# A change to a kernel

A Trainium2 kernel in raw Bass. Each change is traced through the code before it is run; then its result is given, and at the end why.

## The inputs

From the reference program:

~~~python
D_MODEL = 1024
BATCH = 1
SEQ = 512
DEPTH = 1
DEC_BATCH = 8
DEC_SEQ = 4
PAST_LEN = 4096
PAGE_SIZE = 128
HG_HEADS = 8
HG_DK = 128
HG_DV = 128
HG_WIDTH = HG_HEADS * HG_DK
HG_CHUNK = 64
SC_WIDTH = 1024
CONV_W = 3
N_GROUPS = 4
EXPERTS_PER_GROUP = 8
N_EXPERTS = N_GROUPS * EXPERTS_PER_GROUP
TOP_K = 2
D_EXPERT = 256
PLE_DIM = 256
EPS = 1e-6
IN_SIZES = (HG_WIDTH, HG_WIDTH, HG_WIDTH, HG_WIDTH, SC_WIDTH, SC_WIDTH, SC_WIDTH, D_MODEL, D_MODEL)
IN_COLS = 4 * HG_WIDTH + 3 * SC_WIDTH + 2 * D_MODEL
kernel_name = 'hgrn2_shortconv_hiermoe_ple_decode_step'
_drawn_inputs = setup_inputs
def setup_inputs(seed: int = 0) -> dict:
    key = jax.random.key(seed)
    ks = jax.random.split(key, 32)
    nrm = lambda k, shape, s=1.0: jax.random.normal(k, shape, jnp.float32) * s
    gain = lambda k, shape: 1.0 + 0.01 * jax.random.normal(k, shape, jnp.float32)
    return {
        'x_prompt': nrm(ks[0], (BATCH, SEQ, D_MODEL)),
        'x_sample': nrm(ks[1], (DEC_BATCH, DEC_SEQ, D_MODEL)),
        'state_hgrn': nrm(ks[2], (DEPTH, DEC_BATCH, HG_HEADS, HG_DK, HG_DV), 0.5),
        'state_conv': nrm(ks[3], (DEPTH, DEC_BATCH, CONV_W - 1, SC_WIDTH)),
        'p_prompt': nrm(ks[4], (DEPTH, BATCH, SEQ, PLE_DIM)),
        'p_sample': nrm(ks[5], (DEPTH, DEC_BATCH, DEC_SEQ, PLE_DIM)),
        'g_mix': gain(ks[6], (DEPTH, D_MODEL)),
        'w_in': nrm(ks[7], (DEPTH, D_MODEL, IN_COLS), D_MODEL ** -0.5),
        'hg_lower': nrm(ks[8], (DEPTH, HG_WIDTH)),
        'g_hg_out': gain(ks[9], (DEPTH, HG_WIDTH)),
        'w_br_a': nrm(ks[10], (DEPTH, HG_WIDTH, D_MODEL), HG_WIDTH ** -0.5),
        'w_conv': nrm(ks[11], (DEPTH, CONV_W, SC_WIDTH), CONV_W ** -0.5),
        'w_br_b': nrm(ks[12], (DEPTH, SC_WIDTH, D_MODEL), SC_WIDTH ** -0.5),
        'w_out': nrm(ks[13], (DEPTH, D_MODEL, D_MODEL), D_MODEL ** -0.5),
        'g_ffn': gain(ks[14], (DEPTH, D_MODEL)),
        'w_router_group': nrm(ks[15], (DEPTH, D_MODEL, N_GROUPS), D_MODEL ** -0.5),
        'b_router_group': nrm(ks[16], (DEPTH, N_GROUPS), 0.01),
        'w_router_expert': nrm(ks[17], (DEPTH, D_MODEL, N_EXPERTS), D_MODEL ** -0.5),
        'b_router_expert': nrm(ks[18], (DEPTH, N_EXPERTS), 0.01),
        'w_gate': nrm(ks[19], (DEPTH, N_EXPERTS, D_MODEL, D_EXPERT), D_MODEL ** -0.5),
        'w_up': nrm(ks[20], (DEPTH, N_EXPERTS, D_MODEL, D_EXPERT), D_MODEL ** -0.5),
        'w_down': nrm(ks[21], (DEPTH, N_EXPERTS, D_EXPERT, D_MODEL), D_EXPERT ** -0.5),
        'g_ple': gain(ks[22], (DEPTH, D_MODEL)),
        'w_ple_gate': nrm(ks[23], (DEPTH, D_MODEL, D_MODEL), D_MODEL ** -0.5),
        'w_ple_proj': nrm(ks[24], (DEPTH, PLE_DIM, D_MODEL), PLE_DIM ** -0.5),
        'g_final': gain(ks[25], (D_MODEL,)),
    }
def setup_inputs(seed=0):
    import zlib
    import numpy as np
    out = dict(_drawn_inputs(seed))
    spreads = {}
    factors = {'g_hg_out': 21.247,
     'b_router_expert': 9.715,
     'g_ple': 64.0,
     'g_final': 31.052,
     'g_ffn': 5.115,
     'b_router_group': 8.0}
    for name, (base, spread) in spreads.items():
        noise = np.random.default_rng([zlib.crc32(name.encode()), seed]).standard_normal(out[name].shape)
        drawn = base * np.exp(spread * noise) if base else spread * noise
        out[name] = __import__('jax').numpy.asarray(drawn.astype(out[name].dtype))
    for name, factor in factors.items():
        out[name] = (out[name] * factor).astype(out[name].dtype)
    return out
~~~

## The kernel

This version passes the check below. Parts that the changes do not touch are left out, as marked.

~~~python
from contextlib import ExitStack
import numpy as np
import concourse.bass as bass
from concourse import mybir
F32 = mybir.dt.float32
I32 = mybir.dt.int32
U32 = mybir.dt.uint32
U8 = mybir.dt.uint8
ALU = mybir.AluOpType
ACT = mybir.ActivationFunctionType
AX = mybir.AxisListType
P = 128
D = 1024
# ... lines 14 to 17 left out
T = TP + TS
HF = T // 2
TOK = [128, 128, 128, 128, TS]
NT = len(TOK)
# ... lines 22 to 25 left out
NE, NG, EG = 32, 4, 8
# ... lines 27 to 29 left out
CAP = 64
# ... lines 31 to 33 left out
FREE = 4096
# ... lines 35 to 87 left out
def layer(nc, a, o):
# ... lines 89 to 152 left out
    with ExitStack() as ctx:
        def sb(name, shape, dt=F32):
            return ctx.enter_context(nc.sbuf_tensor(name, shape, dt))
        def sem(name):
            return ctx.enter_context(nc.semaphore(name))
        W = sb("weights", [P, 2, KT, 512])
        arena = sb("arena", [P, sum(s for _, s in MIX)])
# ... lines 160 to 186 left out
        S = R["S"].rearrange("p (c d) -> p c d", c=NC)
# ... lines 188 to 235 left out
        xg = [area(at, D), area(R["C@"], D)]
# ... lines 237 to 239 left out
        SL = area(EB[2] + 6144 + D + 512, NT * 2 * CAP).rearrange("p (t k s) -> p t k s", t=NT, k=2)
        RV = area(R["C@"] + NT * PLE + 2 * T, NT * 2 * 4 * NE).rearrange("p (t k j e) -> p t k j e", t=NT, k=2, j=4)
        assert EB[2] + 6144 + D + 512 + NT * 2 * CAP <= R["C@"]
# ... lines 243 to 246 left out
        tb = area(at, NE * 4).bitcast(I32).rearrange("p (e c) -> p e c", e=NE)
# ... lines 248 to 264 left out
        before = area(at + 456, 2 * NE).rearrange("p (k e) -> p k e", k=2)
        at += 456 + 2 * NE
        iota64 = area(at, CAP)
        vl = area(at + CAP, NT * 8).rearrange("p (t k j) -> p t k j", t=NT, k=2)
        at += CAP + NT * 8
# ... lines 270 to 272 left out
        yo = [x[UP:UP + CAP] for x in xg]
# ... lines 274 to 284 left out
        ps = ctx.enter_context(nc.psum_tensor("ps", [P, 8, 512], F32))
        x1_dram = nc.dram_tensor("token_rows", [T, D], F32).ap()
# ... lines 287 to 340 left out
        def rstd(v, link, sums, r):
            u = nw[0:r.shape[0], 0:r.shape[1]]
            link(v.tensor_scalar(sums, sums, -0.5 / D, -0.5 * EPS, ALU.mult, ALU.add))
            link(v.tensor_scalar(r.bitcast(I32), sums.bitcast(I32), -0.5, float(0x5F3759DF - (1 << 30) - (1 << 22)), ALU.mult, ALU.add))
            for _ in range(3):
# ... lines 346 to 350 left out
                link(v.scalar_tensor_tensor(r, u, 1.5, r, ALU.add, ALU.mult))
# ... lines 352 to 374 left out
        def load_gate_up(sp, e):
            sp.dma_start(wg[e % 6], a["w_gate"][0, e].rearrange("(p k) n -> p k n", k=KT)).then_inc(gu_loaded[e % 6], 16)
            sp.dma_start(wu[e % 6], a["w_up"][0, e].rearrange("(p k) n -> p k n", k=KT)).then_inc(gu_loaded[e % 6], 16)
        def load_down(sp, e):
            sp.dma_start(wdn[e % 6], a["w_down"][0, e].rearrange("(p k) n -> p k n", k=2)).then_inc(dn_loaded[e % 6], 16)
        with nc.Block() as block:
            @block.sync
            def _(sp):
# ... lines 383 to 402 left out
                for i, (kind, x) in enumerate(ev):
                    while n_chunk[0] < len(chunks) and first_use[n_chunk[0] - 2] == i:
                        load_chunk()
                    if (kind, x) == ("cvout", 0):
                        for key in (("o", 7), ("os", 7), ("si", 7, 0), ("si", 7, 1)):
                            full(sp, key)
                        load_gate_up(sp, 0)
                        load_down(sp, 0)
# ... lines 411 to 449 left out
            def _(pool):
# ... lines 451 to 454 left out
                def weight_sums(n):
# ... lines 456 to 459 left out
                    for i, (role, x, y, op) in enumerate((("P5", A21, A22, ALU.add), ("P6", SW[:, 0], A11, ALU.subtract),
# ... lines 461 to 473 left out
                def link(ins):
                    ins.then_inc(act_step, 1)
                    act.wait_ge(act_step, step.next())
# ... lines 477 to 588 left out
            def _(dve):
                v = nc.vector
                step, a2d_n = Count(), Count()
                def link(ins):
                    ins.then_inc(dve_step, 1)
                    dve.wait_ge(dve_step, step.next())
                def from_act():
                    dve.wait_ge(a2d, a2d_n.next())
                def sigmoid(x):
                    return v.tensor_scalar(x, x, 0.5, 0.5, ALU.mult, ALU.add)
# ... lines 599 to 611 left out
                def add_up(kind, p, role):
# ... lines 613 to 616 left out
                    if role == "P2":
                        taken(dve, ("P1", kind, p))
                        v.tensor_tensor(lo0, ps[:, b, 0:HF], E[:, 0, :], ALU.add).then_inc(freed, 1)
                    elif role == "P6":
                        v.tensor_tensor(hi1, ps[:, b, 0:HF], E[:, 0, :], ALU.add).then_inc(freed, 1)
                        taken(dve, ("P6", kind, p))
                    elif role == "P5":
                        taken(dve, ("P5", kind, p))
                        link(v.tensor_tensor(hi0, hi1, E[:, 1, :], ALU.add))
                    elif role == "P3":
                        v.tensor_tensor(hi0, ps[:, b, 0:HF], hi0, ALU.add).then_inc(freed, 1)
                    elif role == "P7":
                        v.tensor_tensor(lo1, ps[:, b, 0:HF], hi1, ALU.add).then_inc(freed, 1)
                        taken(dve, ("P7", kind, p))
                        v.tensor_tensor(hi1, lo1, E[:, 1, :], ALU.add).then_inc(quad_done, 1)
                    elif role == "P4":
                        dve.wait_ge(quad_done, pair_no[kind, p] + 1)
                        v.tensor_tensor(lo1, ps[:, b, 0:HF], lo1, ALU.add).then_inc(freed, 1)
# ... lines 635 to 639 left out
                for kind, x in ev:
# ... lines 641 to 674 left out
                    elif kind == "gates":
# ... lines 676 to 687 left out
                        for h in range(GH):
                            for c in range(NC):
                                s = slice(c * P, c * P + P)
                                v.tensor_tensor_scan(cum[:, h, s], ones[:, :], qc[:, h, s], 0.0, ALU.mult,
                                                     ALU.add).then_inc(dve_step, 1)
                                step.next()
                            v.tensor_tensor_scan(cum[:, h, TP:T], keep[:, :], qc[:, h, TP:T], 0.0, ALU.mult,
                                                 ALU.add).then_inc(dve_step, 1)
# ... lines 696 to 781 left out
                    elif kind == "stA":
# ... lines 783 to 790 left out
                        for c in range(1, NC):
                            ins = v.scalar_tensor_tensor(S[:, c, :], S[:, c - 1, :], El[:, h, c:c + 1],
                                                         ps[:, b, c * P:c * P + P], ALU.mult, ALU.add)
# ... lines 794 to 801 left out
                    elif kind == "stD":
# ... lines 803 to 806 left out
                        for i in range(2):
                            b, freed = full(dve, ("si", x, i))
                            y = S0[:, s, 4 * i:4 * i + 4, :]
                            v.tensor_tensor(y, y, ps[:, b, :].rearrange("p (b d) -> p b d", b=4), ALU.add).then_inc(freed, 1)
# ... lines 811 to 823 left out
                    elif kind == "conv":
# ... lines 825 to 832 left out
                        for i in (1, 2):
                            link(v.scalar_tensor_tensor(cv, u[:, i:i + TP], w[i], cv, ALU.mult, ALU.add))
                            link(v.scalar_tensor_tensor(cvs, us[:, :, i:i + TB], w[i], cvs, ALU.mult, ALU.add))
# ... lines 836 to 869 left out
                    elif kind == "ya":
                        pair_done(kind, x)
                        for j in (2 * x, 2 * x + 1):
                            y = tmp[:, j % 2, :]
                            link(v.tensor_tensor(y, y, GA[:, j, :], ALU.mult))
                            link(v.tensor_tensor(m[:, j, :], m[:, j, :], y, ALU.add))
# ... lines 876 to 968 left out
                    elif kind == "diag":
                        for h in range(GH):
                            b = empty(("diag", x, h))
                            for c in range(NC):
                                ins = mm(ps[:, b, P * c:P * c + P], X[:, h, c * P:c * P + P], Q[:, h, c * P:c * P + P],
                                         start=True, stop=True)
                            ins.then_inc(bank_ready[b], 1)
                        b = empty(("diags", x))
                        for h in range(GH):
                            ins = mm(ps[0:TS, b, h * TS:h * TS + TS], X[:, h, TP:T], Q[:, h, TP:T], start=True, stop=True)
                        ins.then_inc(bank_ready[b], 1)
                    elif kind == "stA":
                        g, h = x // 4, x % 4
                        if h == 0:
                            after_banks(pe, [("kT", g, i) for i in range(GH)] + [("kTs", g)])
                            for t in range(NT):
                                taken(pe, ("v", (g, t)))
                        b = empty(("inc", x))
                        for c in range(NC):
                            ins = mm(ps[:, b, c * P:c * P + P], ktT[:, h, c, :], V[:, c, h * P:h * P + P], start=True, stop=True)
                        ins.then_inc(bank_ready[b], 1)
                    elif kind == "stB":
                        g, h, s = x // 4, x % 4, x % 2
                        if h == 0:
                            after_banks(pe, [("diag", g, i) for i in range(GH)] + [("diags", g)])
                        after_banks(pe, [("inc", x)])
                        b = empty(("o", x))
                        hv = slice(h * P, h * P + P)
                        for c in range(NC):
                            cc = slice(c * P, c * P + P)
                            ins = mm(ps[:, b, cc], V[:, c, hv], A[:, h, cc], start=True, stop=(c == 0))
                            if c:
                                ins = mm(ps[:, b, cc], S[:, c - 1, :], qc[:, h, cc], start=False, stop=True)
                        ins.then_inc(bank_ready[b], 1)
                    elif kind == "stC":
                        g, h, s = x // 4, x % 4, x % 2
                        hv = slice(h * P, h * P + P)
                        b = empty(("os", x))
                        pe.wait_ge(s0_loaded[s], 16 * (x // 2 + 1))
                        mm(ps[:, b, 0:TS], V[0:TS, 4, hv], A[0:TS, h, TP:T], start=True, stop=False)
                        for r in range(NB):
                            ins = mm(ps[:, b, r * TB:r * TB + TB], S0[:, s, r, :], qc[:, h, TP + r * TB:TP + r * TB + TB],
                                     start=False, stop=(r == NB - 1))
                        ins.then_inc(bank_ready[b], 1)
                    elif kind == "stD":
                        h = x % 4
                        pe.wait_ge(vb_ready, x + 1)
                        for i in range(2):
                            b = empty(("si", x, i))
                            mm(ps[:, b, :], ktTs[0:TS, h, :], Vb[0:TS, 4 * i:4 * i + 4, :].rearrange("p b d -> p (b d)"),
                               start=True, stop=True).then_inc(bank_ready[b], 1)
                    elif kind == "stat":
                        from_dve()
                        if x == 1:
                            pe.wait_ge(tails_ready, 1)
                        for s in range(2):
                            b = empty(("stat", x, s))
                            mm(ps[:, b, 0:HF], ones[:, :], squares_of(x)[:, s * HF:s * HF + HF], start=True, stop=True).then_inc(bank_ready[b], 1)
                    elif kind == "pT":
                        r, b = TOK[x], 4 + x % 4
                        if x == 0:
                            pe.wait_ge(p_loaded, 32)
                            after_banks(pe, [("stat", j, s) for j in (6, 7) for s in range(2)])
                        if x == 4:
                            pe.wait_ge(pt_copied, 1)
                        for k in range(2):
                            ins = tr(ps[:, b, k * P:k * P + r], pt[0:r, x, k * P:k * P + P], ident[0:r, 0:r])
                        ins.then_inc(pt_ready, 1)
                    elif kind == "cvout":
                        from_dve()
                        after_banks(pe, [("si", 7, 0), ("os", 7)])
                        for k in range(KT):
                            ins = tr(ps[0:18, 6 + k // 4, (k % 4) * P:(k % 4) * P + P], ul[:, k, :], ident[:, :])
                        ins.then_inc(rows_ready, 1)
        x1_ready, r_ready = sem("x1_ready"), sem("rstd_ready")
        x1_out, root_ready, wr_ready = sem("x1_rows_out"), sem("root_ready"), sem("router_weights_scaled")
        ORDER = (NT - 1, 0, 1, 2, 3)
        wo_ready, h2t_ready, h2t_copied, lg_ready = sem("wo_ready"), sem("h2t_ready"), sem("h2t_copied"), sem("logits_ready")
        exp_asked, exp_done, m_ready, rank_ready = sem("exp_asked"), sem("exp_done"), sem("chosen_ready"), sem("rank_ready")
        rec_ready, rec_out, table_sum = sem("rec_ready"), sem("rec_out"), sem("table_summed")
# ... lines 1049 to 1054 stand in the diff
                nc.gpsimd.indirect_dma_start(
                    out=tab_dram, out_offset=bass.IndirectOffsetOnAxis(ap=slot[0:n, t, k:k + 1], axis=0),
                    in_=rec[0:n, t, k, :], in_offset=None).then_inc(rec_out, 16)
        with nc.Block() as block:
            @block.sync
            def _(sp):
                for e in (1, 2, 3):
                    load_gate_up(sp, e)
                    load_down(sp, e)
                for i, t in enumerate(ORDER):
# ... lines 1065 to 1073 stand in the diff
            def _(pool):
                nc.gpsimd.memset(xg[0], 0.0).then_inc(xg_zero, 1)
                pool.wait_ge(tab_set, 16)
# ... lines 1077 to 1082 stand in the diff
                def project(i, cols):
                    t, b = ORDER[i], 2 * (i % 2)
                    if i >= 2:
                        pe.wait_ge(x1_ready, i - 1)
                    for k in range(KT):
                        for s in cols:
                            ins = mm(ps[at_half(t, s), b + s, :], m[:, k, tok(t)], W[:, s, k, :], start=(k == 0), stop=(k == KT - 1))
                    if 1 in cols:
                        ins.then_inc(wo_ready, 1)
                def route(i):
                    t, n = ORDER[i], TOK[ORDER[i]]
                    pe.wait_ge(x1_ready, i + 1)
                    if i:
                        pe.wait_ge(h2t_copied, i)
                    for k in range(KT):
                        ins = tr(ps[:, 4 + k // 4, (k % 4) * P:(k % 4) * P + n], x1[0:n, t, k * P:k * P + P], ident[0:n, 0:n])
                    ins.then_inc(h2t_ready, 1)
                    pe.wait_ge(h2t_copied, i + 1)
                    if i:
                        pe.wait_ge(exp_asked, i)
                    else:
                        pe.wait_ge(wr_ready, 1)
                    for k in range(KT):
                        ins = mm(ps[0:n, 6, 0:36], h2T[:, k, 0:n], wr[:, k, :], start=(k == 0), stop=(k == KT - 1))
                    ins.then_inc(lg_ready, 1)
                def before_rank(i):
                    n = TOK[ORDER[i]]
                    if i:
                        pe.wait_ge(rec_ready, i)
                    for j in range(i):
                        u = ORDER[j]
                        mm(ps[0:n, 7, 0:NE], ones[0:TOK[u], 0:n], M[0:TOK[u], u, :], start=(j == 0), stop=False)
                def own_rank(i):
                    t, n = ORDER[i], TOK[ORDER[i]]
                    pe.wait_ge(m_ready, i + 1)
                    mm(ps[0:n, 7, 0:NE], tri[0:n, 0:n], M[0:n, t, :], start=(i == 0), stop=True).then_inc(rank_ready, 1)
                def rank(i):
                    before_rank(i), own_rank(i)
                def table(i):
                    t = ORDER[i]
                    pe.wait_ge(slots_ready, i + 1)
                    for k in range(2):
                        ins = mm(ps[0:CAP, 2, 0:4 * NE], SL[0:TOK[t], t, k, :], RV[0:TOK[t], t, k].rearrange("p j e -> p (j e)"),
                                 start=(i == 0 and k == 0), stop=(i == NT - 1 and k == 1))
                    return ins
                def total(i):
                    u = ORDER[i]
                    return mm(ps[:, 3, 0:NE], ones[0:TOK[u], :], M[0:TOK[u], u, :], start=(i == 0), stop=(i == NT - 1))
                pe.wait_ge(wo_loaded[0], 16)
                project(1, (0,))
                pe.wait_ge(wo_loaded[1], 16)
                project(0, (0, 1))
                project(1, (1,))
                route(0)
                project(2, (0,))
                rank(0)
                route(1)
                project(2, (1,))
                rank(1)
                project(3, (0,))
                route(2)
                project(3, (1,))
                rank(2)
                project(4, (0,))
                route(3)
                for i in range(3):
                    table(i)
                    total(i)
                project(4, (1,))
                rank(3)
                route(4)
                before_rank(4)
                table(3)
                total(3)
                own_rank(4)
                table(4).then_inc(table_sum, 1)
                total(4).then_inc(rank_ready, 1)
            @block.scalar
            def _(act):
                step = Count()
                def link(ins):
                    ins.then_inc(step2["act"], 1)
                    act.wait_ge(step2["act"], step.next())
                def norm(i):
# ... lines 1167 to 1170 left out
                    nc.scalar.activation(xg[1][0:n, :], x1[0:n, t, :], ACT.Square, accum_out=ss[0:n, t:t + 1]).then_inc(r_ready, 1)
# ... lines 1172 to 1191 left out
            def _(dve):
                v = nc.vector
                step = Count()
                def link(ins):
                    ins.then_inc(step2["dve"], 1)
                    dve.wait_ge(step2["dve"], step.next())
                dve.wait_ge(x1_loaded, NT * 16)
                dve.wait_ge(r_loaded, 7 * 16)
                v.tensor_tensor(wr, wr, gffn.unsqueeze(2).to_broadcast([P, KT, 36]), ALU.mult).then_inc(wr_ready, 1)
                link(v.memset(rec, 0))
                for k in range(2):
                    link(v.tensor_copy(rec[:, :, k, 0], tokno))
                    link(v.tensor_scalar(rec[:, :, k, 1], tokno, float(k * T), None, ALU.add))
                    link(v.tensor_scalar(vl[:, :, k, 0], tokno, float(-FREE), None, ALU.add))
                    link(v.tensor_scalar(vl[:, :, k, 1], tokno, float(k * T - FREE), None, ALU.add))
                link(v.tensor_copy(iota64[:, 0:NE], iota))
                link(v.tensor_scalar(iota64[:, NE:2 * NE], iota, float(NE), None, ALU.add))
                link(v.memset(g8, -3.0e38))
                def residual(i):
                    t, n, b = ORDER[i], TOK[ORDER[i]], 2 * (i % 2)
                    dve.wait_ge(wo_ready, i + 1)
                    y = x1[0:n, t, :].rearrange("p (s d) -> p s d", s=2)
                    if n <= UP:
                        link(v.tensor_copy(moved[0:n], ps[at_half(t, 1), b + 1, :]))
                        link(v.tensor_tensor(y[:, 0], y[:, 0], ps[0:n, b, :], ALU.add))
                        v.tensor_tensor(y[:, 1], y[:, 1], moved[0:n], ALU.add).then_inc(x1_ready, 1)
                    else:
                        v.tensor_tensor(y, y, ps[0:n, b:b + 2, :], ALU.add).then_inc(x1_ready, 1)
                def root(i):
                    t, n = ORDER[i], TOK[ORDER[i]]
                    dve.wait_ge(r_ready, i + 1)
                    rstd(v, link, ss[0:n, t:t + 1], rs[0:n, t:t + 1])
                def choose(i):
                    t, n = ORDER[i], TOK[ORDER[i]]
                    dve.wait_ge(lg_ready, i + 1)
                    L = lg[0:n, :]
                    link(v.scalar_tensor_tensor(L, ps[0:n, 6, 0:36], rs[0:n, t:t + 1], rb[0:n, :], ALU.mult, ALU.add))
                    link(v.tensor_copy(g8[0:n, 0:4], L[:, 0:4]))
                    link(v.max(top[0:n, 0, :], g8[0:n, :]))
                    link(v.max_index(topi[0:n, 0, :], top[0:n, 0, :], g8[0:n, :]))
                    link(v.tensor_scalar(rf[0:n, 2:3], top[0:n, 0, 0:1], -1.0, None, ALU.mult))
                    link(v.tensor_copy(rf[0:n, 4:5], topi[0:n, 0, 0:1]))
                    link(v.tensor_scalar(junk[0:n, 0:4], iota[0:n, 0:4], rf[0:n, 4:5], None, ALU.is_equal))
                    link(v.tensor_tensor(own[0:n], L[:, 4:36].rearrange("p (g e) -> p g e", g=NG),
                                         junk[0:n, 0:4].unsqueeze(2).to_broadcast([n, NG, EG]), ALU.mult))
                    link(v.tensor_reduce(sel[0:n, :], own[0:n].rearrange("p g e -> p e g"), AX.X, ALU.add))
                    link(v.max(top[0:n, 1, :], sel[0:n, :]))
                    link(v.max_index(topi[0:n, 1, :], top[0:n, 1, :], sel[0:n, :]))
                    v.tensor_scalar(rf[0:n, 3:4], top[0:n, 1, 0:1], -1.0, None, ALU.mult).then_inc(exp_asked, 1)
                    link(v.tensor_copy(rf[0:n, 5:7], topi[0:n, 1, 0:2]))
                    link(v.scalar_tensor_tensor(rf[0:n, 7:9], rf[0:n, 4:5].to_broadcast([n, 2]), float(EG), rf[0:n, 5:7],
                                                ALU.mult, ALU.add))
                    link(v.tensor_tensor(oh[0:n], iota[0:n, :].unsqueeze(1).to_broadcast([n, 2, NE]),
                                         rf[0:n, 7:9].unsqueeze(2).to_broadcast([n, 2, NE]), ALU.is_equal))
                    v.tensor_tensor(M[0:n, t, :], oh[0:n, 0, :], oh[0:n, 1, :], ALU.add).then_inc(m_ready, 1)
                def place(i):
                    t, n = ORDER[i], TOK[ORDER[i]]
                    dve.wait_ge(exp_done, i + 1)
                    link(v.tensor_scalar(rf[0:n, 9:10], rf[0:n, 1:2], 1.0, rf[0:n, 0:1], ALU.add, ALU.mult))
                    link(v.reciprocal(rf[0:n, 11:12], rf[0:n, 9:10]))
                    link(v.tensor_tensor(rf[0:n, 12:13], rf[0:n, 11:12], rf[0:n, 1:2], ALU.mult))
                    link(v.tensor_copy(vl[0:n, t, :, 2], rf[0:n, 11:13]))
                    link(v.tensor_copy(vl[0:n, t, :, 3], rs[0:n, t:t + 1].to_broadcast([n, 2])))
                    if i == 0:
                        dve.wait_ge(xg_zero, 1)
                    link(v.tensor_tensor(RV[0:n, t], oh[0:n].unsqueeze(2).to_broadcast([n, 2, 4, NE]),
                                         vl[0:n, t].unsqueeze(3).to_broadcast([n, 2, 4, NE]), ALU.mult))
                    dve.wait_ge(rank_ready, i + 1)
                    link(v.tensor_tensor(before[0:n], oh[0:n], ps[0:n, 7, 0:NE].unsqueeze(1).to_broadcast([n, 2, NE]), ALU.mult))
                    link(v.tensor_reduce(rf[0:n, 13:15], before[0:n], AX.X, ALU.add))
                    v.tensor_tensor(SL[0:n, t], iota64[0:n, :].unsqueeze(1).to_broadcast([n, 2, CAP]),
                                    rf[0:n, 13:15].unsqueeze(2).to_broadcast([n, 2, CAP]), ALU.is_equal).then_inc(slots_ready, 1)
                    link(v.scalar_tensor_tensor(slot[0:n, t, :], rf[0:n, 7:9], float(RANKS), rf[0:n, 13:15], ALU.mult, ALU.add))
                    link(v.tensor_copy(rec[0:n, t, :, 2:4].bitcast(F32), vl[0:n, t, :, 2:4]))
                    v.engine_nop().then_inc(rec_ready, 1)
                for i in range(2):
                    residual(i)
                    root(i)
                for i in range(NT):
                    choose(i)
                    if 0 < i < NT - 1:
                        residual(i + 1)
                    place(i)
# ... lines 1275 to 1290 stand in the diff
        ht_ready, ht_copied, dn_ready = sem("hidT_ready"), sem("hidT_copied"), sem("down_ready")
        yo_a, yo_v = sem("rows_copied_act"), sem("rows_copied_dve")
        y_out = [sem(f"expert_rows_out{i}") for i in range(2)]
        vstep = sem("expert_dve_step")
        pp_half = sem("ple_proj_half_copied")
        PPB = (0, 2, 6, 6, 6)
        over = nc.values_load(flag, min_val=0, max_val=1)
        y_in = [sem(f"expert_rows_in{t}") for t in range(NT)]
        def keep_proj(act, t):
            act.wait_ge(pp_ready, t + 1)
            nc.scalar.activation(ppr[t][0:TOK[t], 0:512], ps[at_half(t, 0), PPB[t], :], ACT.Copy).then_inc(pp_half, 1)
            act.wait_ge(pp_half, t + 1)
            nc.scalar.activation(ppr[t][0:TOK[t], 512:1024], ps[at_half(t, 1), PPB[t] + 1, :], ACT.Copy).then_inc(pp_copied, 1)
        def load_rows(sp, t, landed):
            rows = y_dram.rearrange("(k t) d -> t k d", k=2)[tok(t)]
            sp.dma_start(yk[t][0:TOK[t]], rows).then_inc(landed, 16)
        with nc.Block() as block:
            @block.sync
            def _(sp):
                for e in range(NE - 6):
                    sp.wait_ge(gu_ready, e + 1)
                    load_gate_up(sp, e + 6)
                    if e:
                        sp.wait_ge(dn_ready, e)
                        load_down(sp, e + 5)
                sp.wait_ge(dn_ready, NE - 6)
                load_down(sp, NE - 1)
                for c in range(2):
                    sp.wait_ge(dn_ready, NE - 5 + 2 * c)
                    if c:
                        sp.dma_start(gfin, a["g_final"].unsqueeze(0).to_broadcast([P, D])).then_inc(gf_loaded, 16)
                    sp.dma_start(wpg[c], a["w_ple_gate"][0][:, 512 * c:512 * c + 512].rearrange("(k p) n -> p k n", p=P)).then_inc(ple_w, 16)
                for s in range(2):
                    sp.wait_ge(y_out[s], 16 * (NE // 2))
                for t in range(NT):
                    load_rows(sp, t, y_in[t])
            @block.gpsimd
            def _(pool):
                zero, bound = pool.to_reg(0), pool.alloc_register("bound")
                def gather(e):
                    s = e % 2
                    if e >= 2:
                        pool.wait_ge(t_ready, e - 1)
                    pool.reg_add(bound, zero, T - 1)
                    nc.gpsimd.indirect_dma_start(out=xg[s][0:CAP], out_offset=None, in_=x1_dram,
                                                 in_offset=bass.IndirectOffsetOnAxis(ap=tb[0:CAP, e, 0:1], axis=0),
                                                 bounds_check=bound, oob_is_err=False).then_inc(gathered[s], 16)
                def scatter(e):
                    s = e % 2
                    pool.wait_ge(yo_a, e + 1)
                    pool.wait_ge(yo_v, e + 1)
                    pool.reg_add(bound, zero, 2 * T - 1)
# ... lines 1343 to 1350 stand in the diff
                        gather(e + 3)
                    scatter(e)
                pool.wait_ge(rec_out, 16 * 2 * NT)
            @block.tensor
            def _(pe):
                mm, tr = nc.tensor.matmul, nc.tensor.transpose
                def turn(e):
                    s = e % 2
                    pe.wait_ge(gathered[s], 16 * (e // 2 + 1))
                    if e:
                        pe.wait_ge(t_copied, e)
                    for k in range(KT):
                        ins = tr(ps[:, k // 4, (k % 4) * P:(k % 4) * P + CAP], xg[s][0:CAP, k:D:KT], ident[0:CAP, 0:CAP])
                    ins.then_inc(t_ready, 1)
                def gate_up(e):
                    s = e % 2
                    pe.wait_ge(gu_loaded[e % 6], 32 * (e // 6 + 1))
                    pe.wait_ge(t_copied, e + 1)
                    if e >= 2:
                        pe.wait_ge(hid_ready, e - 1)
                    for k in range(KT):
                        for u, w in enumerate((wg, wu)):
                            ins = mm(ps[u * UP:u * UP + CAP, 2 + s, 0:DE], xgT[s][:, k, :], w[e % 6][:, k, :],
                                     start=(k == 0), stop=(k == KT - 1))
                    ins.then_inc(gu_ready, 1)
                def down(e):
                    s = e % 2
                    pe.wait_ge(dn_loaded[e % 6], 16 * (e // 6 + 1))
                    pe.wait_ge(ht_copied, e + 1)
                    if e:
                        pe.wait_ge(yo_a, e)
                        pe.wait_ge(yo_v, e)
                    for k in range(2):
                        for c in range(2):
                            ins = mm(ps[c * UP:c * UP + CAP, 4 + c, :], hidT[s][:, k, :], wdn[e % 6][:, k, 512 * c:512 * c + 512],
                                     start=(k == 0), stop=(k == 1))
                    ins.then_inc(dn_ready, 1)
                turn(0)
                turn(1)
                gate_up(0)
                for e in range(NE):
                    pe.wait_ge(hid_ready, e + 1)
                    for k in range(2):
                        ins = tr(ps[:, 6, k * P:k * P + CAP], hid[e % 2][0:CAP, k:DE:2], ident[0:CAP, 0:CAP])
                    ins.then_inc(ht_ready, 1)
                    if e + 1 < NE:
                        gate_up(e + 1)
                    if e + 2 < NE:
                        turn(e + 2)
                    down(e)
                pe.wait_ge(pp_loaded, 16)
                for t in range(2):
                    ple_proj(pe, t, PPB[t])
            @block.scalar
            def _(act):
                def gate(e):
                    s = e % 2
                    act.wait_ge(gu_ready, e + 1)
                    if e >= 2:
                        act.wait_ge(hid_ready, e - 1)
                    nc.scalar.activation(sg[s][0:CAP], ps[0:CAP, 2 + s, 0:DE], ACT.Tanh,
                                         scale=half_rt[0:CAP, e:e + 1]).then_inc(tanh_done, 1)
                    nc.scalar.activation(up[s][0:CAP], ps[UP:UP + CAP, 2 + s, 0:DE], ACT.Copy,
                                         scale=tb[0:CAP, e:e + 1, 3].bitcast(F32)).then_inc(up_copied, 1)
                def rows_out(e):
                    s = e % 2
                    act.wait_ge(dn_ready, e + 1)
                    if e >= 2:
                        act.wait_ge(y_out[s], 16 * (e // 2))
                    nc.scalar.activation(yo[s][:, 0:512], ps[0:CAP, 4, :], ACT.Copy).then_inc(yo_a, 1)
                gate(0)
                for e in range(NE):
                    if e + 1 < NE:
                        gate(e + 1)
                    rows_out(e)
                for t in range(2):
                    keep_proj(act, t)
            @block.vector
            def _(dve):
                v = nc.vector
                def copy_t(e):
# ... lines 1432 to 1435 left out
                    v.tensor_tensor(xgT[s], ps[:, 0:2, :].rearrange("p s (k t) -> p (s k) t", k=4)[:, :, 0:CAP],
                                    gperm.unsqueeze(2).to_broadcast([P, KT, CAP]), ALU.mult).then_inc(t_copied, 1)
                def gate(e):
                    s = e % 2
                    dve.wait_ge(tanh_done, e + 1)
                    v.tensor_scalar(sg[s][0:CAP], sg[s][0:CAP], 0.5, 0.5, ALU.mult, ALU.add).then_inc(vstep, 1)
                    dve.wait_ge(vstep, 2 * e + 1)
                    v.scalar_tensor_tensor(sg[s][0:CAP], ps[0:CAP, 2 + s, 0:DE], tb[0:CAP, e:e + 1, 3].bitcast(F32), sg[s][0:CAP],
# ... lines 1444 to 1448 left out
                    v.scalar_tensor_tensor(hid[s][0:CAP], sg[s][0:CAP], tb[0:CAP, e:e + 1, 2].bitcast(F32),
                                           up[s][0:CAP], ALU.mult, ALU.mult).then_inc(hid_ready, 1)
                def rows_out(e):
# ... lines 1452 to 1455 left out
                    v.tensor_copy(yo[s][:, 512:1024], ps[UP:UP + CAP, 5, :]).then_inc(yo_v, 1)
# ... lines 1457 to 1459 left out
                for e in range(NE):
# ... lines 1461 to 1463 left out
                    v.tensor_copy(hidT[e % 2], ps[:, 6, 0:DE].rearrange("p (k t) -> p k t", k=2)[:, :, 0:CAP]).then_inc(ht_copied, 1)
# ... lines 1465 to 1469 left out
        f_w, f_tab, f_xg, f_y, f_rows, f_half = (sem("more_" + n) for n in ("weights", "table", "gathered", "stored", "rows_in", "half_root"))
        f_t, f_tc, f_gu, f_tanh, f_hid, f_ht, f_hc, f_dn, f_yo, f_v = (sem("more_" + n) for n in (
            "transposed", "copied", "gate_up", "tanh", "hid", "hidT", "hidT_copied", "down", "rows", "dve_step"))
        BLOCKS = (T - CAP + P - 1) // P
        with nc.If(over > 0):
            with nc.Block() as block:
                @block.sync
                def _(sp):
                    def blocks(e):
                        for b in range(BLOCKS):
                            if not (isinstance(e, int) and b == 0):
                                sp.wait_ge(f_y, 16 * BLOCKS * e + 16 * b)
                            if b == 0:
                                one = bass.ds(e, 1)
# ... lines 1484 to 1487 left out
                            sp.dma_start(ftab, tab_dram[bass.ds(RANKS * e + P * b + CAP, P), :]).then_inc(f_tab, 16)
# ... lines 1489 to 1498 left out
                def _(pool):
                    zero, bound = pool.to_reg(0), pool.alloc_register("more_bound")
                    with pool.Fori(0, NE * BLOCKS) as j:
                        pool.wait_ge(f_tab, 16 * j + 16)
                        pool.reg_add(bound, zero, T - 1)
                        nc.gpsimd.indirect_dma_start(out=xg[0], out_offset=None, in_=x1_dram,
                                                     in_offset=bass.IndirectOffsetOnAxis(ap=ftab[:, 0:1], axis=0),
                                                     bounds_check=bound, oob_is_err=False).then_inc(f_xg, 16)
                        pool.wait_ge(f_yo, j + 1)
                        pool.reg_add(bound, zero, 2 * T - 1)
                        nc.gpsimd.indirect_dma_start(out=y_dram, out_offset=bass.IndirectOffsetOnAxis(ap=ftab[:, 1:2], axis=0),
                                                     in_=xg[0], in_offset=None, bounds_check=bound,
                                                     oob_is_err=False).then_inc(f_y, 16)
                @block.tensor
                def _(pe):
                    mm, tr = nc.tensor.matmul, nc.tensor.transpose
                    with pe.Fori(0, NE * BLOCKS) as j:
                        pe.wait_ge(f_xg, 16 * j + 16)
                        for k in range(KT):
                            ins = tr(ps[:, k // 4, (k % 4) * P:(k % 4) * P + P], xg[0][:, k:D:KT], ident[:, :])
# ... lines 1519 to 1541 left out
                def _(dve):
                    v = nc.vector
                    with dve.Fori(0, NE * BLOCKS) as j:
# ... lines 1545 to 1550 left out
                        v.tensor_scalar(sg[0], sg[0], 0.5, 0.5, ALU.mult, ALU.add).then_inc(f_v, 1)
# ... lines 1552 to 1561 left out
                        v.tensor_copy(xg[0].rearrange("p (s d) -> p s d", s=2), ps[:, 4:6, :]).then_inc(f_yo, 1)
# ... lines 1563 to 1568 left out
        with nc.Block() as block:
# ... lines 1570 to 1636 left out
            def _(dve):
                v = nc.vector
                step = Count()
                def link(ins):
                    ins.then_inc(step3["dve"], 1)
                    dve.wait_ge(step3["dve"], step.next())
                def experts_in(t):
                    n, x = TOK[t], x1[0:TOK[t], t, :]
                    dve.wait_ge(y_in[t], 16)
                    link(v.tensor_tensor(x, x, yk[t][0:n, 0, :], ALU.add))
                    v.tensor_tensor(x, x, yk[t][0:n, 1, :], ALU.add).then_inc(x2_ready, 1)
# ... lines 1648 to 1664 left out
                for t in range(NT):
# ... lines 1666 to 1672 left out
                    link(v.scalar_tensor_tensor(s, s, 1.0, ppr[t][0:n, :], ALU.add, ALU.mult))
                    v.scalar_tensor_tensor(x, s, 0.5, x, ALU.mult, ALU.add).then_inc(x3_ready, 1)
# ... lines 1675 to 1720 left out
~~~

## The check

Each version is built for the chip and then run in the instruction-level simulator with its race detector on. The run must end, and the outputs must be finite and agree with the reference within bounds. A version can fail by a data race, a semaphore race, a deadlock, NaN or inf, wrong values, a read of memory that it has not written, or a refusal by the build. The simulator fills memory that was never written with NaN and refuses most reads of bytes that still belong to an earlier tile.

## Change 1, to the kernel above

~~~diff
--- before.py
+++ after.py
@@ -1049,6 +1049,8 @@
         slots_ready = sem("slots_ready")
         step2 = {k: sem(f"{k}_step2") for k in ("act", "dve")}
         xg_zero = sem("token_rows_zeroed")
+        gathered = [sem(f"gathered{i}") for i in range(2)]
+        rows_named = sem("table_rows_named")
         def keep_slots(t):
             n = TOK[t]
             for k in range(2):
@@ -1065,9 +1067,12 @@
                     sp.wait_ge(x1_ready, i + 1)
                     sp.dma_start(x1_dram[tok(t), :], x1[0:TOK[t], t, :]).then_inc(x1_out, 16)
                 sp.wait_ge(wo_ready, NT)
-                for e in (4, 5):
-                    load_gate_up(sp, e)
-                    load_down(sp, e)
+                load_gate_up(sp, 4)
+                load_down(sp, 4)
+                load_gate_up(sp, 5)
+                sp.wait_ge(gathered[0], 16)
+                sp.wait_ge(gathered[1], 16)
+                load_down(sp, 5)
                 sp.dma_start(wpp, a["w_ple_proj"][0].rearrange("(k p) n -> p k n", p=P)).then_inc(pp_loaded, 16)
                 sp.wait_ge(x1_out, 16 * NT)
             @block.gpsimd
@@ -1077,6 +1082,14 @@
                 for i, t in enumerate(ORDER[0:NT - 1]):
                     pool.wait_ge(rec_ready, i + 1)
                     keep_slots(t)
+                zero, bound = pool.to_reg(0), pool.alloc_register("first_bound")
+                pool.reg_add(bound, zero, T - 1)
+                pool.wait_ge(x1_out, 16 * NT)
+                pool.wait_ge(rows_named, 1)
+                for e in range(2):
+                    nc.gpsimd.indirect_dma_start(out=xg[e][0:CAP], out_offset=None, in_=x1_dram,
+                                                 in_offset=bass.IndirectOffsetOnAxis(ap=tb[0:CAP, e, 0:1], axis=0),
+                                                 bounds_check=bound, oob_is_err=False).then_inc(gathered[e], 16)
             @block.tensor
             def _(pe):
                 mm, tr = nc.tensor.matmul, nc.tensor.transpose
@@ -1275,16 +1288,15 @@
                     if 0 < i < NT - 1:
                         root(i + 1)
                 dve.wait_ge(table_sum, 1)
-                link(v.tensor_scalar(tb[0:CAP, :, 0:2].rearrange("p e c -> p c e"),
-                                     ps[0:CAP, 2, 0:2 * NE].rearrange("p (c e) -> p c e", c=2), float(FREE), None, ALU.add))
+                v.tensor_scalar(tb[0:CAP, :, 0:2].rearrange("p e c -> p c e"),
+                                ps[0:CAP, 2, 0:2 * NE].rearrange("p (c e) -> p c e", c=2), float(FREE), None,
+                                ALU.add).then_inc(rows_named, 1)
                 link(v.tensor_copy(tb[0:CAP, :, 2:4].bitcast(F32).rearrange("p e c -> p c e"),
                                    ps[0:CAP, 2, 2 * NE:4 * NE].rearrange("p (c e) -> p c e", c=2)))
                 link(v.tensor_scalar(half_rt[0:CAP, :], ps[0:CAP, 2, 3 * NE:4 * NE], 0.5, None, ALU.mult))
                 dve.wait_ge(rank_ready, NT + 1)
                 link(v.tensor_reduce(rf[:, 15:16], ps[:, 3, 0:NE], AX.X, ALU.max))
                 link(v.tensor_scalar(flag, rf[0:1, 15:16], float(CAP), None, ALU.is_gt))
-        gathered = [sem(f"gathered{i}") for i in range(2)]
-        g_idx, s_idx = sem("gather_index"), sem("scatter_index")
         t_ready, t_copied = sem("xg_transposed"), sem("xgT_copied")
         gu_ready, tanh_done, hid_ready = sem("gate_up_ready"), sem("tanh_done"), sem("hid_ready")
         up_copied = sem("up_copied")
@@ -1343,8 +1355,7 @@
                     nc.gpsimd.indirect_dma_start(out=y_dram, out_offset=bass.IndirectOffsetOnAxis(ap=tb[0:CAP, e, 1:2], axis=0),
                                                  in_=yo[s], in_offset=None,
                                                  bounds_check=bound, oob_is_err=False).then_inc(y_out[s], 16)
-                for e in range(3):
-                    gather(e)
+                gather(2)
                 keep_slots(ORDER[NT - 1])
                 for e in range(NE):
                     if e + 3 < NE:
~~~

### Trace

1. The hunks in order.
- Hunk 1: `gathered[0..1]` is now created before block 2, and a new semaphore `rows_named` is added.
- Hunk 2 (SP): `load_down(sp, 5)` now follows `wait_ge(gathered[0], 16)` and `wait_ge(gathered[1], 16)`.
- Hunk 3 (Pool, block 2): register `first_bound`, waits `x1_out >= 80` and `rows_named >= 1`, then gathers 0 and 1 into `xg[0][0:64]` and `xg[1][0:64]`.
- Hunk 4 (DVE): the write of `tb[0:CAP, :, 0:2]` loses its `link` and increments `rows_named`. The old `gathered` definition goes, and so do `g_idx` and `s_idx`.
- Hunk 5 (Pool, block 3): only `gather(2)` remains in front of `keep_slots(ORDER[NT - 1])`.

2. Names. `gathered` is defined before the closures of blocks 2 and 3 use it. No printed line uses `g_idx` or `s_idx`; the whole Pool stream of block 3 is printed and waits on neither. Semaphores change by +1 and -2. `zero, bound = pool.to_reg(0), pool.alloc_register(...)` is the form already used in block 3, under a different name. `reg_add` comes before both DMAs and `bound` is not rewritten between them.

3. Can the SP wait close a cycle? `gathered[e]` needs Pool to pass `x1_out >= 80`. SP issues those five stores in its second loop, before the new wait. It also needs `rows_named`, hence `table_sum`, hence PE's `table(4)`. PE in block 2 waits on `wo_loaded`, `x1_ready`, `h2t_copied`, `exp_asked`, `wr_ready`, `rec_ready`, `m_ready` and `slots_ready`; none of these comes from `load_down(5)` or `wpp`. Pool first takes `rec_ready` 1 to 4, from DVE `place(0..3)`, and DVE needs nothing from Pool but `xg_zero`, incremented by Pool's first instruction. There is no cycle. Weights 5 are first read in block 3 behind `dn_loaded[5] >= 16`, and `wpp` behind `pp_loaded >= 16`.

4. Is the source in DRAM complete? Five stores, for t = 4, 0, 1, 2, 3, each add 16 to `x1_out`, total 80. Only the full count shows that all of them landed, and Pool waits for exactly `16 * NT` = 80. The Trainium skill's page "DMA: Bandwidth & Descriptors" says that data has landed only once the full increment has arrived, and this wait meets that. No later increment of `x1_out` is printed.

5. Are the indices complete? `tb[..., 0:2]` is written by the `tensor_scalar` carrying `rows_named`, and Pool waits for it. Its PSUM source, bank 2, was closed by `table(4)` before `table_sum`. Row 0:64 of column 0 for e = 0, 1 is therefore written. Empty slots give 0 + 4096, above T - 1 = 543, and are skipped with `oob_is_err=False`.

6. Does dropping the link expose DVE? The next instruction copies bank 2 columns 64:128 into `tb[..., 2:4]`. It neither reads nor writes what the first one wrote; both only read PSUM. `half_rt` reads PSUM too. `step.next()` is called only inside `link`, so the count against `step2["dve"]` stays matched. Later readers of `tb[..., 1]` are Pool DMAs, and Pool has waited on `rows_named`.

7. Does the DVE write of `tb[..., 2:4]` race with the DMA reading `tb[0:CAP, e, 0:1]`? For e = 1 the DMA reads int32 element 4 of each row; the write touches 2, 3, 6, 7, and so on. The bytes are disjoint. The element lies inside the span of the write, though, so only a detector that rounds strided patterns to intervals would object. Nothing printed says that it does.

8. Who else touches `xg[1]` in block 2? ACT's `norm(i)` writes squares into `xg[1][0:n, :]` with `r_ready`. DVE `root(0)`, `root(1)` run first, then `root(2..4)` at i = 1..3. `root(4)` waits `r_ready >= 5`, which precedes `table_sum` and `rows_named`. All five ACT writes are thus complete before gather 1. `RV` begins at `C@` + 1280 + 1088 = `C@` + 2368, past `C@` + 1024, so it does not meet `xg[1]`. The remaining ACT lines, 1172 to 1191, are left out.

9. Who touches `xg[0]`? Pool's `memset(xg[0], 0.0)` increments `xg_zero`. Is the memset complete before the gather DMA, given that queue order is no completion order? DVE waits `xg_zero >= 1` in `place(0)`, then `rec_ready` rises, and Pool waits `rec_ready`. That closes it by semaphores.

10. Could `xg[0]` overlap something still live? The start `at` is left out. DVE writes `M`, `rec`, `vl`, `rf` before waiting for `xg_zero`, so an overlap with the memset would already have been an unordered write. `RV` and `SL` are written after that wait and may share bytes. Their last reader is `table(4)`, which carries `table_sum`; the gather is behind it. `total(4)` still reads `M` and `ones` at that time, and of `M` only the slice of tile 4 belongs to the first group. `slot` and `rec` were already live for tile 3 when the old gathers ran ahead of `keep_slots(ORDER[NT - 1])`, so an overlap there would be old damage, not new.

11. Skipped rows. `xg[0]` keeps zeros or finite table values. `xg[1]` keeps squares: tiles 0 to 3 cover 128 partitions, so rows 0:64 are written. No NaN enters, and slots with zero weight are not stored because their scatter index 4096 exceeds 2T - 1.

12. Counts in block 3. `gathered[0]` starts at 16, `gather(2)` makes 32, and `turn(2)` waits 16 * 2 = 32. `gather(2)` waits `t_ready >= 1`, incremented by `turn(0)`, which has itself passed `gathered[0] >= 16`. `gathered[1]` stays 16 until `gather(3)`, behind `t_ready >= 2` from `turn(1)`. For e = 31, `gathered[1]` reaches 256 = 16 * 16. The loop issues e + 3 for 3..31, so with 0, 1, 2 each expert is gathered once. SP's waits of 16 finish inside block 2, before any second increment, so they cannot meet a foreign one.

13. `keep_slots` DMAs from block 2 may be in flight beside the gathers; they write `tab_dram` and read `slot` and `rec`, different from `x1_dram` and `xg`. `rec_out` is still waited at 160 at the end of block 3.

14. Weighing. The riskiest new access is the gather into `xg[1]` inside the block where ACT uses it as scratch; `dve.wait_ge(r_ready, i + 1)` for i = 4 ahead of `rows_named` closes it. For `xg[0]` the chain `xg_zero`, `rec_ready` closes the pair with the memset. What remains is the interleaved `tb` access and the hidden ACT lines. A pass is expected.

Verdict before the run: it passes the check (chance of passing: 87 in 100).

### Result

The version passed the check. It also gave the right result on a Trainium2 chip.

## Why change 1 passed

A near version failed with a data race:

~~~text
RaceCondition: Single-core race (core 0)
WRITE(arena) without proper synchronization with prior op READ(arena) which is PE instruction #1860, but this WRITE is only synchronized with PE instructions through #1859. The current op is SDMA packets on HWDGE queue of SP (qSPDynamicHW) engines 0,1,2,3,4,5,6,7,8,9,10,11,12,13,14,15 (#107 on engine 0).
Prior Instruction I-6131 :  PE Matmult wait:S[w_out_loaded0]>=16 out=[dt.float32@ps_set+1024:[[4096, 128], [1, 512]]] in=[dt.float32@weights_set:[[8192, 128], [1, 512]], dt.float32@arena_set:[[43592, 128], [1, 128]]] start_tensor_calc=True stop_tensor_calc=False tile_size=(128, 128) tile_position=(0, 0) 
[cut]
~~~

From that version to this one:

~~~diff
--- before.py
+++ after.py
@@ -1061,5 +1061,5 @@
             @block.sync
             def _(sp):
-                for e in (1, 2, 3, 4):
+                for e in (1, 2, 3):
                     load_gate_up(sp, e)
                     load_down(sp, e)
@@ -1068,5 +1068,9 @@
                     sp.dma_start(x1_dram[tok(t), :], x1[0:TOK[t], t, :]).then_inc(x1_out, 16)
                 sp.wait_ge(wo_ready, NT)
+                load_gate_up(sp, 4)
+                load_down(sp, 4)
                 load_gate_up(sp, 5)
+                sp.wait_ge(gathered[0], 16)
+                sp.wait_ge(gathered[1], 16)
                 load_down(sp, 5)
                 sp.dma_start(wpp, a["w_ple_proj"][0].rearrange("(k p) n -> p k n", p=P)).then_inc(pp_loaded, 16)
@@ -1294,5 +1298,4 @@
                 link(v.tensor_reduce(rf[:, 15:16], ps[:, 3, 0:NE], AX.X, ALU.max))
                 link(v.tensor_scalar(flag, rf[0:1, 15:16], float(CAP), None, ALU.is_gt))
-        g_idx, s_idx = sem("gather_index"), sem("scatter_index")
         t_ready, t_copied = sem("xg_transposed"), sem("xgT_copied")
         gu_ready, tanh_done, hid_ready = sem("gate_up_ready"), sem("tanh_done"), sem("hid_ready")
~~~

The place most easily broken is the prefetch of expert 4. Its target shares `arena` bytes with data that block 2's PE still reads as `m`. The near version issued `load_gate_up` and `load_down` for e = 4 in the first SP loop, ahead of `sp.wait_ge(wo_ready, NT)`. The message names a queued SP DMA writing `arena` against PE #1860. That matmult waits on `w_out_loaded0` >= 16, reads a [128, 128] slice of `arena` and writes at `ps` offset 1024, which is bank 2. This is the first matmul of `project(1, (0,))`, reading `m[:, k, tok(t)]`. The DMA was ordered only through #1859. Which of the expert 4 transfers it was is not named; the diff makes one of them likely.

Here expert 4 stays behind `sp.wait_ge(wo_ready, NT)`. Each `project` with `1 in cols` adds 1, so the fifth comes from `project(4, (1,))`, the last reader of `m`. The deciding rule comes from code and message: a weight load into bytes that `m` holds must be ordered behind the last reader of `m`, which that count shows here.

The moved gathers hold too. Pool waits for `x1_out` at 80 and for `rows_named`. ACT's five uses of `xg[1]` end before DVE's last `r_ready` wait, which precedes `rows_named`. `xg_zero` then `rec_ready` order the memset.

The trace in hindsight. The forecast was right. Steps 4, 5, 8, 9, 10 and 12 decided it, closing the DRAM source, the indices, both `xg` buffers and the counts. Step 3 examined the regrouped loads only for a cycle and for their first readers; it did not ask which live bytes they overwrite. That left out the `m` hazard which the near version shows, kept closed here by the `wo_ready` wait. Steps 8 and 10 rested partly on left-out lines (ACT's remainder and the start of `xg[0]`). The simulator pass settles the open doubt of step 7: the detector accepted the write of `tb[..., 2:4]` beside the gather's index read. It also shows no overlap that the detector objects to in the hidden places.

To carry over. When prefetch DMAs are regrouped or moved across waits, check which live data their target bytes still hold, and that the wait left in front of them counts the last reader of that data, besides checking the consumers' load semaphores.
